# A change to a kernel

A Trainium2 kernel in raw Bass. Each change is traced through the code before it is run; then its result is given, and at the end why.

## The inputs

From the reference program:

~~~python
D_MODEL = 1024
BATCH = 1
SEQ = 1024
DEPTH = 2
CHUNK = 64
N_MIXERS = 2
N_GLA_LAYERS = (DEPTH + 1) // 2
N_SGU_LAYERS = DEPTH // 2
EPS = 1e-6
GLA_HEADS = 4
GLA_DK = D_MODEL // 2 // GLA_HEADS
GLA_DV = D_MODEL // GLA_HEADS
GLA_HK = GLA_HEADS * GLA_DK
GLA_HV = GLA_HEADS * GLA_DV
GLA_GATE_RANK = 16
GLA_TAU = 16.0
GLA_IN = 2 * GLA_HK + 2 * GLA_HV + GLA_GATE_RANK
SGU_BLOCK = 128
SGU_GROUPS = 4
SGU_FFN = 4 * D_MODEL
SGU_HALF = SGU_FFN // 2
SGU_GC = SGU_HALF // SGU_GROUPS
N_GROUPS = 4
EXPERTS_PER_GROUP = 8
N_EXPERTS = N_GROUPS * EXPERTS_PER_GROUP
TOP_K = 2
EXPERT_FF = D_MODEL // 2
ROUTE_BLOCK = 128
kernel_name = "hybrid_gla_sgu_hier_moe"
_drawn_inputs = setup_inputs
def setup_inputs(seed: int = 0) -> dict:
    key = jax.random.key(seed)
    ks = jax.random.split(key, 24)
    f32 = jnp.float32
    nrm = lambda k, shape, s: jax.random.normal(k, shape, f32) * s
    NA, NS = N_GLA_LAYERS, N_SGU_LAYERS
    return {
        "x": nrm(ks[0], (BATCH, SEQ, D_MODEL), 1.0),
        "gla_norm": 1.0 + nrm(ks[1], (NA, D_MODEL), 0.02),
        "gla_w_in": nrm(ks[2], (NA, D_MODEL, GLA_IN), D_MODEL ** -0.5),
        "gla_w_gate_up": nrm(ks[3], (NA, GLA_GATE_RANK, GLA_HK), GLA_GATE_RANK ** -0.5),
        "gla_b_gate": nrm(ks[4], (NA, GLA_HK), 0.1),
        "gla_head_g": 1.0 + nrm(ks[5], (NA, GLA_HEADS, GLA_DV), 0.02),
        "gla_w_out": nrm(ks[6], (NA, GLA_HV, D_MODEL), GLA_HV ** -0.5),
        "sgu_norm": 1.0 + nrm(ks[7], (NS, D_MODEL), 0.02),
        "sgu_w_in": nrm(ks[8], (NS, D_MODEL, SGU_FFN), D_MODEL ** -0.5),
        "sgu_ln_g": 1.0 + nrm(ks[9], (NS, SGU_HALF), 0.02),
        "sgu_ln_b": nrm(ks[10], (NS, SGU_HALF), 0.02),
        "sgu_w_s": nrm(ks[11], (NS, SGU_GROUPS, SGU_BLOCK, SGU_BLOCK), SGU_BLOCK ** -0.5),
        "sgu_b_s": 1.0 + nrm(ks[12], (NS, SGU_GROUPS, SGU_BLOCK), 0.1),
        "sgu_w_out": nrm(ks[13], (NS, SGU_HALF, D_MODEL), SGU_HALF ** -0.5),
        "moe_norm": 1.0 + nrm(ks[14], (DEPTH, D_MODEL), 0.02),
        "moe_w_group": nrm(ks[15], (DEPTH, D_MODEL, N_GROUPS), D_MODEL ** -0.5),
        "moe_b_group": nrm(ks[16], (DEPTH, N_GROUPS), 0.01),
        "moe_w_sub": nrm(ks[17], (DEPTH, N_GROUPS, D_MODEL, EXPERTS_PER_GROUP), D_MODEL ** -0.5),
        "moe_b_sub": nrm(ks[18], (DEPTH, N_GROUPS, EXPERTS_PER_GROUP), 0.01),
        "moe_w1": nrm(ks[19], (DEPTH, N_EXPERTS, D_MODEL, EXPERT_FF), D_MODEL ** -0.5),
        "moe_w3": nrm(ks[20], (DEPTH, N_EXPERTS, D_MODEL, EXPERT_FF), D_MODEL ** -0.5),
        "moe_w2": nrm(ks[21], (DEPTH, N_EXPERTS, EXPERT_FF, D_MODEL), EXPERT_FF ** -0.5),
        "final_norm": 1.0 + nrm(ks[22], (D_MODEL,), 0.02),
    }
def setup_inputs(seed=0):
    import zlib
    import numpy as np
    out = dict(_drawn_inputs(seed))
    spreads = {}
    factors = {'sgu_ln_g': 4.86,
     'sgu_ln_b': 4.296,
     'moe_b_group': 3.299,
     'moe_b_sub': 2.723,
     'final_norm': 2.816}
    for name, (base, spread) in spreads.items():
        noise = np.random.default_rng([zlib.crc32(name.encode()), seed]).standard_normal(out[name].shape)
        drawn = base * np.exp(spread * noise) if base else spread * noise
        out[name] = __import__('jax').numpy.asarray(drawn.astype(out[name].dtype))
    for name, factor in factors.items():
        out[name] = (out[name] * factor).astype(out[name].dtype)
    return out
~~~

## The kernel

This version passes the check below. Parts that the changes do not touch are left out, as marked.

~~~python
from contextlib import ExitStack
import concourse.bass as bass
from concourse import mybir
F32 = mybir.dt.float32
F32R = mybir.dt.float32r
BF16 = mybir.dt.bfloat16
I32 = mybir.dt.int32
U32 = mybir.dt.uint32
ALU = mybir.AluOpType
ACT = mybir.ActivationFunctionType
AX_X = mybir.AxisListType.X
P = 128
D = 1024
SEQ = 1024
TILES = SEQ // P
DC = D // P
# ... lines 17 to 20 left out
HEADS = 4
# ... lines 22 to 31 left out
SG = 4
SLICE = 256
SLICES = HALF // SLICE
NG = 4
NE = 8
EXPERTS = NG * NE
# ... lines 38 to 46 left out
RAW = 4
SPLIT = 2
MOE_SPLIT = 4
BLOCK = 6
AHEAD = 2
GLA_AT = 0
MOE_AT = [HEADS * 4, HEADS * 4 + EXPERTS * BLOCK + SLICES * 3]
SGU_V_AT = MOE_AT[0] + EXPERTS * BLOCK
SGU_U_AT = SGU_V_AT + SLICES
BANK = 512
# ... lines 57 to 62 left out
def build(nc, x, gla_norm, gla_w_in, gla_w_gate_up, gla_b_gate, gla_head_g, gla_w_out,
# ... lines 64 to 66 left out
    with ExitStack() as ctx:
# ... lines 68 to 70 left out
        d.h = nc.dram_tensor("h_rows", (SEQ, D), F32, kind="Internal").ap()
        d.y = nc.dram_tensor("y_rows", (ASSIGN, D), F32, kind="Internal").ap()
# ... lines 73 to 96 left out
def memory(nc, ctx):
    base = (nc.sbuf_base + 63) // 64 * 64
    top = nc.sbuf_usable_end // 32 * 32
    ctx.enter_context(nc.sbuf_tensor("slab", [P, (top - nc.sbuf_base) // 4 - 8], F32))
    at = [base]
# ... lines 102 to 110 left out
    m.x = put("x_sb", [P, TILES, D])
# ... lines 112 to 114 left out
    m.ident = put("ident", [P, P])
    m.ones = put("ones", [P, P], BF16)
    m.before = put("before", [P, P], BF16)
    m.after_f = put("after_f", [P, P])
    m.halves_f = put("halves_f", [P, HALVES])
    m.after = put("after", [P, P], F32R)
# ... lines 121 to 132 left out
    m.gain = put("gain", [P, D])
    at[0] -= 4 * D
    m.glr_t = put("glr_t", [P, SEQ])[0:RANK, :]
    m.gate = put("gate", [P, TOP, TILES])
    region = at[0]
    m.ht_hi = put("ht_hi", [P, DC, SEQ], F32R)
    m.ht_lo = put("ht_lo", [P, DC, SEQ], F32R)
    after_ht = at[0]
    m.h = put("h", [P, H_RING, D])
    after_norm = at[0]
    at[0] = after_ht
    m.z = put("z", [P, TILES, HK])
    m.logsig = put("logsig", [P, TILES, HK])
    assert at[0] >= after_norm
# ... lines 147 to 153 left out
    at[0] = after_ht
# ... lines 155 to 163 left out
    m.head_g = put("head_g", [P, DV])
    m.e_now = put("e_now", [P, CHUNKS])
    m.oss = put("oss", [P, TILES])
    m.ostd = put("ostd", [P, TILES])
    m.orstd = put("orstd", [P, TILES])
    at_o = at[0]
    at[0] = after_ht + 4 * 1024
    m.ot_hi = put("ot_hi", [P, TILES, DV], F32R)
    m.ot_lo = put("ot_lo", [P, TILES, DV], F32R)
    at[0] = top - 256 - 32
    m.e_end = put("e_end", [P, HEADS * CHUNKS])
    assert at_o <= top - 256 - 32
    at[0] = after_ht
    m.v_out = put("v_out", [P, 2, TILES, SLICE])
    at[0] = after_ht
    m.gt_hi = put("gt_hi", [P, 2, SEQ], F32R)
    m.gt_lo = put("gt_lo", [P, 2, SEQ], F32R)
    m.v_s = put("v_s", [P, TILES, SLICE])
    m.ut = put("ut", [P, 2, BANK])
    m.mix = put("mix", [P, BANK])
    m.ln_g = put("ln_g", [P, SLICE])
    m.ln_b = put("ln_b", [P, SLICE])
    m.ws_t = put("ws_t", [P, SG * P])
    m.bs = put("bs", [P, SG * P])
    m.stats = put("stats", [P, TILES, SLICES * 6])
    m.mv = put("mv", [P, TILES, 2])
# ... lines 190 to 196 stand in the diff
    m.r_hi = put("r_hi", [P, DC, ROUTES], F32R)
    m.r_lo = put("r_lo", [P, DC, ROUTES], F32R)
    m.r_bias = put("r_bias", [P, ROUTES])
    m.logit_t = put("logit_t", [ROUTES, SEQ])
    m.logit = put("logit", [P, TILES, ROUTES])
    m.glog = put("glog", [P, TILES, 8])
    m.gmax = put("gmax", [P, TILES, 8])
    m.gidx = put("gidx", [P, TILES, 8], U32)
    m.gsel = put("gsel", [P, TILES])
    m.gexp = put("gexp", [P, TILES, NG])
    m.gw = put("gw", [P, TILES])
    m.goh = put("goh", [P, TILES, NG])
    m.sel = put("sel", [P, TILES, NG, NE])
    m.chosen = put("chosen", [P, TILES, NE])
    m.cmax = put("cmax", [P, TILES, 8])
    m.cidx = put("cidx", [P, TILES, 8], U32)
    m.csel = put("csel", [P, TILES, TOP])
    m.e2 = put("e2", [P, TILES])
    m.eid = put("eid", [P, TOP, TILES])
    m.eoh = put("eoh", [P, TOP * TILES, EXPERTS])
    m.emask = put("emask", [P, TILES, EXPERTS], BF16)
    m.pre = put("pre", [P, TILES + 1, EXPERTS])
    m.rank = put("rank", [P, TILES, EXPERTS])
    m.pick = put("pick", [P, TOP * TILES, EXPERTS])
    m.rk = put("rk", [P, TOP * TILES])
    m.nov = put("nov", [P, EXPERTS])
    m.inc = put("inc", [P, 2, EXPERTS])
    m.ovb = put("ovb", [P, EXPERTS])
    m.q = put("q", [P, TOP * TILES])
    m.ovk = put("ovk", [P, TOP * TILES])
    m.t1 = put("t1", [P, TOP * TILES])
    m.tab = put("tab", [P, 3, COLS])
    m.tok_idx = put("tok_idx", [P, COLS], U32)
    m.dst_idx = put("dst_idx", [P, COLS], U32)
# ... lines 231 to 237 stand in the diff
    at[0] = region
    m.xg = put("xg", [P, 2, D])
    m.xt_hi = put("xt_hi", [P, 2, DC, P], F32R)
    m.xt_lo = put("xt_lo", [P, 2, DC, P], F32R)
    m.sil = put("sil", [P, FF])
    m.hid = put("hid", [P, FF])
    m.hidt_hi = put("hidt_hi", [P, FF], F32R)
    m.hidt_lo = put("hidt_lo", [P, FF], F32R)
    m.y = put("y", [P, 2, D])
    m.tok_col = put("tok_col", [P, 2, 8], U32)
    m.dst_col = put("dst_col", [P, 2, 8], U32)
    m.w_hi += [put(f"w_hi{k}", [P, PIECE], F32R) for k in range(SPLIT, MOE_SPLIT)]
    m.w_lo += [put(f"w_lo{k}", [P, PIECE], F32R) for k in range(SPLIT, MOE_SPLIT)]
    assert at[0] <= after_norm
    at[0] = after_norm
    m.pair = [put("pair0", [P, PAIRS[0], TOP, D])]
    m.squares = put("squares", [P, D])
    at[0] = region
    m.pair.append(put("pair1", [P, PAIRS[1], TOP, D]))
    m.o_out = put("o_out", [P, 4, D])
    assert at[0] <= after_norm
    m.tr = [ctx.enter_context(nc.psum_tensor(f"ps_tr{k}", [P, 2 * BANK], F32)) for k in range(2)]
    m.pj = [ctx.enter_context(nc.psum_tensor(f"ps_pj{k}", [P, BANK], F32)) for k in range(2)]
    m.ps = [ctx.enter_context(nc.psum_tensor(f"ps_aux{k}", [P, BANK], F32)) for k in range(2)]
    return m
def semaphores(nc, ctx):
    def sem(name):
        return ctx.enter_context(nc.semaphore(name))
    def stream(tag):
        q = Names()
        q.full = [sem(f"{tag}_raw_full{k}") for k in range(RAW)]
        q.hi, q.split = sem(f"{tag}_hi_done"), sem(f"{tag}_split_done")
# ... lines 270 to 285 left out
    s.meet = [sem(f"met_{n}") for n in ("pool", "act", "dve", "pe")]
# ... lines 287 to 294 left out
    s.step = sem("dve_step")
    s.given_back = sem("raw_given_back")
    s.routed = sem("routed")
# ... lines 298 to 308 left out
    s.ws_in, s.bn, s.v_in = sem("ws_in"), sem("v_stats"), sem("v_in")
    s.ws_tr, s.ws_masked, s.lvar, s.v_free = sem("ws_turned"), sem("ws_masked"), sem("v_variance"), sem("v_slot_free")
# ... lines 311 to 322 left out
    def __init__(self, engine, sem, at=0):
        self.engine, self.sem, self.at = engine, sem, at
# ... lines 325 to 328 left out
def meet(s, engine, me, n):
    engine.drain().then_inc(s.meet[me], 1)
    for other in range(4):
        if other != me:
            engine.wait_ge(s.meet[other], n)
def split_hi(act, m, st, b, landed, used=None, ring=SPLIT):
    act.wait_ge(st.full[b % RAW], landed)
    if used is not None:
        act.wait_ge(*used)
    act.activation(m.w_hi[b % ring][:], m.raw[:, b % RAW, :], ACT.Copy).then_inc(st.hi, 1)
def split_lo(dve, m, st, b, n, ring=SPLIT):
    dve.wait_ge(st.hi, n + 1)
    dve.tensor_tensor(m.w_lo[b % ring][:], m.raw[:, b % RAW, :], m.w_hi[b % ring][:].bitcast(F32),
                      ALU.subtract).then_inc(st.split, 1)
def wait_split(pe, st, n):
    pe.wait_ge(st.split, n + 1 + RAW)
def raw_count(i, a, b):
    return i * (a // RAW * LANDED) + (b // RAW + 1) * LANDED
# ... lines 347 to 355 left out
def sp_program(sp, m, s, d):
# ... lines 357 to 360 left out
    def slot_free(n):
        sp.wait_ge(s.w.split, n + 1)
# ... lines 363 to 399 left out
def sp_experts(sp, m, s, d, layer):
    def load(i, n, e, b):
        sp.wait_ge(s.w.split, i * (2 * BLOCK) + MOE_AT[layer] + n + 1)
        sp.dma_start(m.raw[:, n % RAW, :], expert_piece(d, layer, e, b)).then_inc(s.w.full[n % RAW], LANDED)
    def expert(i, b):
        first = AHEAD + b * BLOCK
# ... lines 406 to 411 left out
    last = EXPERTS // 2 - 1
    for k in range(AHEAD):
# ... lines 414 to 418 left out
    for k in range(4):
        load(last, AHEAD + BLOCK + k, EXPERTS - 1, 2 + k)
    ov = s.ov[layer]
    sp.wait_ge(s.routed, layer + 1)
    blocks = sp.value_load(m.ov_tab[0:1, OV:OV + 1], min_val=0, max_val=OV)
    with sp.If(blocks > 0):
        sp.wait_ge(s.w.split, MOE_AT[layer] + EXPERTS * BLOCK + RAW)
        with sp.Fori(0, blocks) as j:
            e = sp.value_load(m.ov_tab[0:1, bass.ds(j, 1)], min_val=0, max_val=EXPERTS - 1)
            for b in range(BLOCK):
                sp.wait_ge(ov.split, j * BLOCK + max(b + 1, RAW))
                sp.dma_start(m.raw[:, b % RAW, :], expert_piece(d, layer, e, b)).then_inc(ov.full[b % RAW], LANDED)
        sp.wait_ge(ov.split, blocks * BLOCK + RAW)
# ... lines 432 to 444 left out
def tile_std(act, m, s, n, t, junk):
# ... lines 446 to 449 left out
    act.activation(m.std[:, t:t + 1], m.ss[:, t:t + 1], ACT.Sqrt, scale=1.0 / D, bias=m.eps[:, 0:1]).then_inc(s.std, 1)
def tile_hi(act, m, s, n, t):
    act.wait_ge(s.n_tr, n * TILES + t + 3)
    act.activation(m.ht_hi[:, :, t * P:(t + 1) * P],
                   m.tr[t % 2][:].rearrange("p (c n) -> p c n", c=DC), ACT.Copy).then_inc(s.n_hi, 1)
# ... lines 455 to 466 left out
def norm_dve(dve, m, s, n, step, stored=None, before=None):
# ... lines 468 to 482 left out
def norm_pe(pe, m, s, n):
    with pe.Fori(0, TILES // H_RING) as i:
        for b in range(H_RING):
# ... lines 486 to 488 left out
            for c in range(DC):
                last = pe.transpose(m.tr[b % 2][:, c * P:(c + 1) * P], rows[:, c, :], m.ident[:])
# ... lines 491 to 495 left out
        last = three(pe, out, stationary(c, 0), stationary(c, 1), moving(c, 0), moving(c, 1), c == 0, c == DC - 1)
    last.then_inc(s.pj_full, 1)
def out_tile(pe, m, s, n, t, stationary):
    pe.wait_ge(s.y_used, n + 1)
    for half in range(2):
        for c in range(2):
            at = c * D + half * BANK
# ... lines 503 to 517 left out
def gates_pe(pe, m, s):
# ... lines 519 to 532 left out
    for t in range(TILES):
# ... lines 534 to 537 left out
        pe.matmul(m.ps[t % 2][:], m.after[:], log_hi, start=True, stop=False)
        pe.matmul(m.ps[t % 2][:], m.after[:], log_lo, start=False, stop=True)
# ... lines 540 to 543 left out
    for h in range(HEADS):
        last = pe.transpose(m.tr[0][:, h * CHUNKS:(h + 1) * CHUNKS], m.total[:, h * DK:(h + 1) * DK],
                            m.ident[0:CHUNKS, 0:CHUNKS])
# ... lines 547 to 550 left out
def gates_act(act, m, s):
    for g in range(2):
        act.wait_ge(s.z_mm, g + 1)
        act.activation(m.glr_t[:, g * BANK:(g + 1) * BANK], m.pj[g][0:RANK, :], ACT.Copy).then_inc(s.z_act, 1)
    for t in range(TILES):
        act.wait_ge(s.z_dve, 2 * t + 2)
        act.activation(m.logsig[:, t, :], m.logsig[:, t, :], ACT.Exp).then_inc(s.z_act, 1)
        if t == TILES // 2 - 1:
            split_hi(act, m, s.w, 0, raw_count(0, 4, 0))
# ... lines 560 to 562 left out
    for t in range(TILES + 2):
        if t < TILES:
# ... lines 565 to 567 left out
            act.activation(log_parts(m, t)[0], m.logsig[:, t, :], ACT.Copy).then_inc(s.g_hi, 1)
        if t >= 2:
            u = t - 2
            act.wait_ge(s.dec_mm, u + 1)
            act.activation(m.z[:, u, :], m.ps[u % 2][:], ACT.Exp, scale=1.0 / TAU).then_inc(s.dec_act, 1)
    act.activation(m.total, m.pj[0][0:CHUNKS, :], ACT.Copy).then_inc(s.dec_act, 1)
    act.wait_ge(s.dec_mm, TILES + 1)
    act.activation(m.e_end[:], m.tr[0][:, 0:HEADS * CHUNKS], ACT.Exp, scale=1.0 / TAU)
def gates_dve(dve, m, s, step):
# ... lines 577 to 581 left out
    split_lo(dve, m, s.w, 0, 0)
    for t in range(TILES + 1):
# ... lines 584 to 587 left out
        if t >= 1:
            hi, lo = log_parts(m, t - 1)
            dve.wait_ge(s.g_hi, t)
            dve.tensor_tensor(lo, m.logsig[:, t - 1, :], hi.bitcast(F32), ALU.subtract).then_inc(s.g_lo, 1)
# ... lines 592 to 601 left out
def heads_pe(pe, m, s):
    with pe.Fori(0, HEADS) as h:
# ... lines 604 to 616 left out
        for t in range(TILES):
            rows(4 + t, t, 1)
            if t == 0:
                pe.wait_ge(s.pj_act, first + 4 + 2)
                pe.wait_ge(s.y_used, h * TILES + 2)
                for k in range(TILES):
                    last = pe.transpose(m.tr[0][:, k * P:(k + 1) * P], m.k_t[:, k * P:(k + 1) * P], m.ident[:])
# ... lines 624 to 626 left out
        for t in range(TILES):
            pe.wait_ge(s.pj_act, first + 4 + t + 1 + 2)
            for c in range(2 * t, 2 * t + 2):
                part = slice(c % 2 * CHUNK, (c % 2 + 1) * CHUNK)
                pe.wait_ge(s.s_upd, h * CHUNKS + c + 1)
                pe.matmul(m.ps[c % 2][:, 0:DV], m.kd[part, t, :], m.v[part, t, :],
# ... lines 633 to 642 left out
        def turn(t):
# ... lines 644 to 646 left out
            for c in range(2):
                last = pe.transpose(m.ps[t % 2][:, c * P:(c + 1) * P], o[:, c, :], m.ident[:])
# ... lines 649 to 657 left out
def heads_act(act, m, s):
    def head(h, last):
# ... lines 660 to 662 left out
        for g in range(2):
            full(g)
            act.activation(m.q_t[:, g * BANK:(g + 1) * BANK], m.pj[g][:], ACT.Copy, scale=DK ** -0.5).then_inc(s.pj_act, 1)
        for g in range(2):
            full(2 + g)
            act.activation(m.k_t[:, g * BANK:(g + 1) * BANK], m.pj[g][:], ACT.Copy).then_inc(s.pj_act, 1)
        split_hi(act, m, s.w, 2, raw_count(h, 4, 2))
        for t in range(TILES):
            full(4 + t)
            act.activation(m.v[:, t, :], m.pj[t % 2][:, 0:DV], ACT.Copy).then_inc(s.pj_act, 1)
        split_hi(act, m, s.w, 3, raw_count(h, 4, 3))
# ... lines 674 to 677 left out
        for t in range(TILES):
# ... lines 679 to 681 left out
            act.activation(m.o[:, t, :], m.tr[t % 2][:, 0:DV], ACT.Copy)
# ... lines 683 to 687 left out
        for t in range(TILES):
            act.wait_ge(s.ot_tr, h * TILES + t + 1)
            act.activation(m.ot_hi[:, t, :], m.ps[t % 2][:, 0:DV], ACT.Copy).then_inc(s.ot_hi, 1)
            if t == TILES // 2:
                split_hi(act, m, s.w, 4, raw_count(h, 4, 4))
# ... lines 693 to 697 left out
        else:
            split_hi(act, m, s.w, 5, raw_count(h, 4, 5), (s.y_full, h * TILES + TILES))
    split_hi(act, m, s.w, 1, raw_count(0, 4, 1))
# ... lines 701 to 703 left out
def heads_dve(dve, m, s):
    def head(h):
        dve.wait_ge(s.head_in, h * 32 + 32)
        dve.tensor_copy(m.e_now[:], m.e_end[:, bass.ds(h * CHUNKS, CHUNKS)]).then_inc(s.e_now, 1)
        split_lo(dve, m, s.w, 2, h * 4 + GLA_AT + 2)
# ... lines 709 to 714 left out
        for c in range(CHUNKS):
            dve.wait_ge(s.u_full, h * CHUNKS + c + 1)
            dve.wait_ge(s.o_mm, h * CHUNKS + c + 1)
            if c == 0:
                dve.tensor_copy(m.state[:, 0, :], m.ps[0][:, 0:DV]).then_inc(s.s_upd, 1)
            else:
                dve.wait_ge(s.s_upd, h * CHUNKS + c + 2)
                dve.scalar_tensor_tensor(m.state[:, c % 2, :], m.state[:, (c - 1) % 2, :], m.e_now[:, c:c + 1],
                                         m.ps[c % 2][:, 0:DV], ALU.mult, ALU.add).then_inc(s.s_upd, 1)
            if c == 1:
                split_lo(dve, m, s.w, 3, h * 4 + GLA_AT + 3)
# ... lines 726 to 730 left out
        for t in range(TILES + 2):
# ... lines 732 to 737 left out
            if 1 <= t <= TILES:
                dve.wait_ge(s.ot_hi, h * TILES + t)
                dve.tensor_tensor(m.ot_lo[:, t - 1, :], m.ps[(t - 1) % 2][:, 0:DV],
                                  m.ot_hi[:, t - 1, :].bitcast(F32), ALU.subtract).then_inc(s.ot_lo, 1)
            if t == TILES - 1:
                split_lo(dve, m, s.w, 4, h * 4 + GLA_AT + 4)
            if t >= 2:
                add_rows(dve, m, s, h * TILES + t - 2, t - 2)
    split_lo(dve, m, s.w, 1, 1)
    with dve.Fori(0, HEADS - 1) as h:
        head(h)
        split_lo(dve, m, s.w, 5, h * 4 + GLA_AT + 5)
    head(HEADS - 1)
def sgu_pool(pool, m, s, d):
    pool.dma_start(m.ws[:], d.sgu_w_s[0].rearrange("g t q -> t g q")).then_inc(s.ws_in, 16)
# ... lines 753 to 756 left out
        for b in range(RAW):
            pool.wait_ge(s.pj_act, i * (RAW * TILES) + GROUPS_AT_V + TILES * (b + 1) + 2)
            pool.dma_start(d.v[:, bass.ds(i * (RAW * SLICE) + b * SLICE, SLICE)].rearrange("(t p) c -> p t c", p=P),
                           m.v_out[:, b % 2, :, :]).then_inc(s.v_st, 16)
            pool.wait_ge(s.v_st, i * (16 * RAW) + 16 * (b + 1))
            pool.sem_inc(s.v_free, 1)
    def load(j, v_only=False):
        cols = bass.ds(j * SLICE, SLICE)
        pool.dma_start(m.v_s[:], d.v[:, cols].rearrange("(t p) c -> p t c", p=P)).then_inc(s.v_in, 16)
        if not v_only:
            pool.dma_start(m.ln_g[:], d.sgu_ln_g[0][cols].partition_broadcast(P)).then_inc(s.v_in, 16)
            pool.dma_start(m.ln_b[:], d.sgu_ln_b[0][cols].partition_broadcast(P)).then_inc(s.v_in, 16)
    def scale(j):
        for half in range(2):
            part = m.v_s[:, half * TILES // 2:(half + 1) * TILES // 2, :]
            gain = m.ln_g[:].unsqueeze(1).to_broadcast([P, TILES // 2, SLICE])
            shift = m.ln_b[:].unsqueeze(1).to_broadcast([P, TILES // 2, SLICE])
            pool.wait_ge(s.ln_hat, j * 2 + half + 2)
            pool.tensor_tensor(part, part, gain, ALU.mult).then_inc(s.vn, 1)
            pool.wait_ge(s.vn, j * 4 + 2 * half + 1)
            pool.tensor_tensor(part, part, shift, ALU.add).then_inc(s.vn, 1)
    load(0, v_only=True)
    scale(0)
    with pool.Fori(1, SLICES) as j:
        pool.wait_ge(s.mix_full, j * 4)
        load(j)
        scale(j)
# ... lines 784 to 793 stand in the diff
            for t in range(TILES):
# ... lines 795 to 800 stand in the diff
            wait_split(pe, s.w, i * RAW + SGU_U_AT + 2 * b)
            vt = m.v_s[:].rearrange("p t (n c) -> p t c n", c=2)
            for q in range(5):
                half, c = q // 2, q % 2
                if q < 4:
                    project(pe, s, i * 8 + GROUPS_AT_U + 4 * b + q, m.pj[q % 2][:],
                            lambda k, part: w[part][0][:, k * SLICE:(k + 1) * SLICE].rearrange("p (n c) -> p c n", c=2)[:, c, :],
                            lambda k, part: ht[part][:, k, half * BANK:(half + 1) * BANK])
                if q >= 1:
                    half, c = (q - 1) // 2, (q - 1) % 2
                    if c == 0:
                        pe.wait_ge(s.vn, i * 8 + 4 * b + 2 * half + 2)
                    pe.wait_ge(s.mix_used, i * 8 + 4 * b + q)
                    for k in range(4):
                        last = pe.matmul(m.ps[(q - 1) % 2][:, k * P:(k + 1) * P], vt[:, half * 4 + k, c, :],
                                         m.ws_t[:, bass.ds(i * P, P)], start=True, stop=True)
                    last.then_inc(s.mix_full, 1)
            wait_split(pe, s.w, i * RAW + SGU_U_AT + 2 * b + 1)
            for t in range(TILES):
                if t % 4 == 0:
                    pe.wait_ge(s.gt_lo, i * 8 + 4 * b + t // 4 * 2 + 4)
# ... lines 822 to 829 stand in the diff
            for t in range(TILES):
                act.wait_ge(s.pj_full, i * (RAW * TILES) + GROUPS_AT_V + TILES * b + t + 1)
# ... lines 832 to 837 stand in the diff
        for q in range(4):
            half, c = q // 2, q % 2
            act.wait_ge(s.pj_full, i * 8 + GROUPS_AT_U + 4 * b + q + 1)
            act.wait_ge(s.gt_lo, i * 8 + 4 * b + q + 1)
            act.activation(m.ut[:, q % 2, :], m.pj[q % 2][:], ACT.Gelu).then_inc(s.pj_act, 1)
            act.wait_ge(s.gt, i * 8 + 4 * b + q + 1)
            act.activation(m.gt_hi[:, c, half * BANK:(half + 1) * BANK], m.ut[:, q % 2, :], ACT.Copy).then_inc(s.gt_hi, 1)
        split_hi(act, m, s.w, SGU_U_AT + 2 * b + 2, raw_count(i, 4, SGU_U_AT + 2 * b + 2))
        if last:
            for t in range(TILES):
                next_std(act, m, s, 3, HEADS + SLICES, t, m.v_s[:, 0:D // SLICE, :].rearrange("p t n -> p (t n)"))
        else:
            split_hi(act, m, s.w, SGU_U_AT + 2 * b + 3, raw_count(i, 4, SGU_U_AT + 2 * b + 3),
                     (s.y_full, i * (2 * TILES) + (HEADS + b + 1) * TILES))
    with act.Fori(0, SLICES // 2 - 1) as i:
        slice_(i, 0, False)
        slice_(i, 1, False)
    slice_(SLICES // 2 - 1, 0, False)
    slice_(SLICES // 2 - 1, 1, True)
def sgu_dve(dve, m, s, step):
    dve.wait_ge(s.ws_in, 32)
    dve.memset(m.ws[0:CHUNK, :, CHUNK:P], 0.0).then_inc(s.ws_masked, 1)
    with dve.Fori(0, SLICES // RAW) as i:
        for b in range(RAW):
            for t in range(TILES):
                dve.wait_ge(s.pj_act, i * (RAW * TILES) + GROUPS_AT_V + TILES * b + t + 1 + 2)
                dve.bn_stats(m.stats[:, t, bass.ds(i * (RAW * 6) + b * 6, 6)], m.v_out[:, b % 2, t, :]).then_inc(s.bn, 1)
            split_lo(dve, m, s.w, SGU_V_AT + b + 2, i * RAW + SGU_V_AT + b + 2)
    dve.wait_ge(s.bn, SLICES * TILES + 16)
    for t in range(TILES):
        last = dve.bn_aggr(m.mv[:, t, :], m.stats[:, t, :])
# ... lines 869 to 881 left out
    def slice_(i, b, last):
        for q in range(4):
# ... lines 884 to 886 left out
            dve.tensor_tensor(m.mix[:].rearrange("p (k t) -> p k t", k=4),
                              m.ps[q % 2][:].rearrange("p (k t) -> p k t", k=4), bias, ALU.add).then_inc(s.mix_used, 1)
            dve.wait_ge(s.mix_used, i * 8 + 4 * b + q + 3)
            dve.wait_ge(s.pj_act, i * 8 + GROUPS_AT_U + 4 * b + q + 1 + 2)
            dve.tensor_tensor(m.ut[:, q % 2, :], m.ut[:, q % 2, :], m.mix[:], ALU.mult).then_inc(s.gt, 1)
            dve.wait_ge(s.gt_hi, i * 8 + 4 * b + q + 1)
            cols = slice(half * BANK, (half + 1) * BANK)
            dve.tensor_tensor(m.gt_lo[:, c, cols], m.ut[:, q % 2, :], m.gt_hi[:, c, cols].bitcast(F32),
                              ALU.subtract).then_inc(s.gt_lo, 1)
        for t in range(TILES):
            add_rows(dve, m, s, i * (2 * TILES) + (HEADS + b) * TILES + t, t)
            if t == 1:
                split_lo(dve, m, s.w, SGU_U_AT + 2 * b + 2, i * RAW + SGU_U_AT + 2 * b + 2)
            if 2 <= t < 6 and not last:
                normalise(i * 2 + b + 1, (2 * t - 4, 2 * t - 3))
        if not last:
            split_lo(dve, m, s.w, SGU_U_AT + 2 * b + 3, i * RAW + SGU_U_AT + 2 * b + 3)
    normalise(0, range(TILES))
    with dve.Fori(0, SLICES // 2 - 1) as i:
        slice_(i, 0, False)
        slice_(i, 1, False)
    slice_(SLICES // 2 - 1, 0, False)
    slice_(SLICES // 2 - 1, 1, True)
def route_pool(pool, m, s, d, layer):
    pool.dma_start(m.r_raw[:, :, 0:NG], d.moe_w_group[layer].rearrange("(p c) g -> p c g", c=DC)).then_inc(s.r_in, 16)
    for g in range(NG):
        at = NG + g * NE
        pool.dma_start(m.r_raw[:, :, at:at + NE], d.moe_w_sub[layer][g].rearrange("(p c) e -> p c e", c=DC)).then_inc(s.r_in, 16)
# ... lines 915 to 921 stand in the diff
        for c in range(DC):
            last = three(pe, m.pj[g][0:ROUTES, :], m.r_hi[:, c, :], m.r_lo[:, c, :],
                         m.ht_hi[:, c, cols], m.ht_lo[:, c, cols], c == 0, c == DC - 1)
        last.then_inc(s.r_tr, 1)
    for g in range(2):
        pe.wait_ge(s.r_copied, layer * 2 + g + 1)
        for t in range(g * TILES // 2, (g + 1) * TILES // 2):
# ... lines 929 to 934 stand in the diff
    pe.matmul(m.ps[0][:, 0:TILES * EXPERTS], m.ones[:], flat, start=True, stop=True).then_inc(s.r_mm, 1)
    pe.wait_ge(s.masked, layer * 2 + 2)
# ... lines 937 to 952 stand in the diff
    step(dve.tensor_copy(m.r_hi[:], m.r_raw[:]))
# ... lines 954 to 959 stand in the diff
    step(dve.tensor_copy(m.glog[:, :, 0:NG], m.logit[:, :, 0:NG]))
    for t in range(TILES):
        last = dve.max(m.gmax[:, t, :], m.glog[:, t, :])
    step(last)
    for t in range(TILES):
        last = dve.max_index(m.gidx[:, t, :], m.gmax[:, t, :], m.glog[:, t, :])
    step(last)
    dve.tensor_tensor(m.gexp[:], m.glog[:, :, 0:NG], tiles(m.gmax[:, :, 0:1], TILES, NG), ALU.subtract).then_inc(s.r_act, 1)
    step(dve.tensor_copy(m.gsel[:], m.gidx[:, :, 0]))
    step(dve.tensor_tensor(m.goh[:], tiles(m.count[:, 0:NG].unsqueeze(1), TILES, NG),
                           tiles(m.gsel[:].unsqueeze(2), TILES, NG), ALU.is_equal))
    for g in range(NG):
        at = NG + g * NE
        last = dve.tensor_tensor(m.sel[:, :, g, :], m.logit[:, :, at:at + NE],
                                 tiles(m.goh[:, :, g:g + 1], TILES, NE), ALU.mult)
    step(last)
    step(dve.tensor_reduce(m.chosen[:], m.sel[:].rearrange("p t g e -> p t e g"), AX_X, ALU.add))
    for t in range(TILES):
        last = dve.max(m.cmax[:, t, :], m.chosen[:, t, :])
    step(last)
    for t in range(TILES):
        last = dve.max_index(m.cidx[:, t, :], m.cmax[:, t, :], m.chosen[:, t, :])
    step(last)
    dve.wait_ge(s.r_act, layer * 4 + 2)
    dve.tensor_tensor(m.e2[:], m.cmax[:, :, 1], m.cmax[:, :, 0], ALU.subtract).then_inc(s.r_act, 1)
    step(dve.tensor_reduce(m.gw[:], m.gexp[:], AX_X, ALU.add))
# ... lines 986 to 988 left out
        last = dve.scalar_tensor_tensor(m.eid[:, k, :], m.gsel[:], float(NE), m.csel[:, :, k], ALU.mult, ALU.add)
# ... lines 990 to 1002 left out
    for t in range(TILES):
        step(dve.tensor_tensor(m.pre[:, t + 1, :], m.pre[:, t, :], m.ps[0][:, t * EXPERTS:(t + 1) * EXPERTS], ALU.add))
    step(dve.tensor_tensor(m.rank[:], m.ps[1][:, 0:TILES * EXPERTS].rearrange("p (t e) -> p t e", t=TILES),
                           m.pre[:, 0:TILES, :], ALU.add))
    for k in range(TOP):
        last = dve.tensor_tensor(m.pick[:, k * TILES:(k + 1) * TILES, :], m.eoh[:, k * TILES:(k + 1) * TILES, :],
                                 m.rank[:], ALU.mult)
# ... lines 1010 to 1048 left out
    dve.tensor_scalar(empty, m.ps[1][:, 0:COLS], 0.0, float(NOWHERE), ALU.is_equal, ALU.mult)
    step(dve.tensor_scalar(dst, m.ps[1][:, 0:COLS], float(P), -float(P), ALU.mult, ALU.add))
    step(dve.tensor_tensor(dst, dst, m.ps[1][:, COLS:2 * COLS], ALU.add))
# ... lines 1052 to 1056 left out
    dve.drain().then_inc(s.routed, 1)
# ... lines 1058 to 1079 left out
def turn_rows(pe, m, q, i, a, b):
# ... lines 1081 to 1084 left out
    for c in range(DC):
        last = pe.transpose(m.tr[0][:, c * P:(c + 1) * P], rows[:, c, :], m.ident[:])
# ... lines 1087 to 1092 left out
        last = three(pe, m.pj[bank][:], m.xt_hi[:, slot, row, :], m.xt_lo[:, slot, row, :],
                     m.w_hi[w_slots][:, cols], m.w_lo[w_slots][:, cols], row == 0, row == DC - 1)
    last.then_inc(used, 1)
def turn_hid(pe, m, q, i, a, b):
# ... lines 1097 to 1099 left out
    for c in range(FC):
        last = pe.transpose(m.ps[0][:, c * P:(c + 1) * P], hid[:, c, :], m.ident[:])
    last.then_inc(q.ht_tr, 1)
def narrow(pe, m, q, w_slot, st, n, k, used):
    wait_split(pe, st, n)
    for half in range(2):
        for c in range(2):
            row = 2 * k + c
            at = c * D + half * BANK
# ... lines 1109 to 1112 left out
def rows_hi(act, m, q, i, a, b):
    slot = b % q.ring
    act.wait_ge(q.xt_tr, i * a + b + 1 + q.ring)
    act.activation(m.xt_hi[:, slot], m.tr[0][:].rearrange("p (c n) -> p c n", c=DC), ACT.Copy).then_inc(q.xt_hi, 1)
# ... lines 1117 to 1124 left out
def hid_hi(act, m, q, i, a, b):
    act.wait_ge(q.ht_tr, i * a + b + 1)
    act.activation(m.hidt_hi[:], m.ps[0][:], ACT.Copy).then_inc(q.ht_hi, 1)
def rows_out(act, m, q, i, a, b, count):
# ... lines 1129 to 1131 left out
    act.activation(m.y[:, slot, :], m.tr[1][:], ACT.Copy).then_inc(q.y_act, 1)
# ... lines 1133 to 1136 left out
def hid_lo(dve, m, q, i, a, b):
    dve.wait_ge(q.ht_hi, i * a + b + 1)
    dve.tensor_tensor(m.hidt_lo[:], m.ps[0][:], m.hidt_hi[:].bitcast(F32), ALU.subtract).then_inc(q.ht_lo, 1)
# ... lines 1140 to 1145 left out
    q, at = s.e, layer * EXPERTS
# ... lines 1147 to 1163 left out
def experts_pe(pe, m, s, layer):
    q, at = s.e, layer * EXPERTS
    def w_piece(i, n):
        return i * (2 * BLOCK) + MOE_AT[layer] + n, n % MOE_SPLIT
    def x_w1(i, b, k):
# ... lines 1169 to 1171 left out
        n, slot = w_piece(i, (b - 1) * BLOCK + AHEAD + 2 + k if b > 0 else k)
        wide(pe, m, q, slot, s.w, n, k, b % 2, 0, q.used)
    def expert(i, b, w1=True, turn=True):
        first = AHEAD + b * BLOCK
# ... lines 1176 to 1195 left out
    last = EXPERTS // 2 - 1
# ... lines 1197 to 1199 left out
    expert(last, 0, turn=False)
    expert(last, 1, w1=False, turn=False)
    def body(j):
# ... lines 1203 to 1207 left out
        for k in range(4):
            wide(pe, m, oq, k % MOE_SPLIT, st, j * BLOCK + k, k % 2, 0, k // 2, oq.used)
        turn_hid(pe, m, oq, j, 1, 0)
        pe.wait_ge(oq.ht_lo, j + 2)
        for k in range(2):
            narrow(pe, m, oq, k % MOE_SPLIT, st, j * BLOCK + 4 + k, k, oq.used)
    overflow(pe, m, body)
def experts_act(act, m, s, layer):
    q, at = s.e, layer * EXPERTS
    base = layer * EXPERTS * BLOCK
    def used(i, n):
        return i * (2 * BLOCK) + base + n + 1
    def hi(i, n):
        last_use = (q.used, used(i, n - MOE_SPLIT)) if n >= MOE_SPLIT else None
        split_hi(act, m, s.w, n, raw_count(i, 2 * BLOCK, MOE_AT[layer] + n), last_use, MOE_SPLIT)
    def expert(i, b, w1=True, turn=True):
        first = AHEAD + b * BLOCK
        if w1:
            hi(i, first + 4)
            hi(i, first + 5)
        hid_hi(act, m, q, i, 2, at + b)
        if w1:
            hi(i, first + 6)
            hi(i, first + 7)
            silu(act, m, q, used(i, first + 3))
            hi(i, first + 8)
        if turn:
            rows_hi(act, m, q, i, 2, at + b + 2)
# ... lines 1236 to 1244 stand in the diff
    rows_hi(act, m, q, 0, 2, at + 1)
    last = EXPERTS // 2 - 1
    with act.Fori(0, last) as i:
        for b in range(2):
            expert(i, b)
    expert(last, 0, turn=False)
    expert(last, 1, w1=False, turn=False)
    def body(j):
        act.wait_ge(q.used, (layer + 1) * EXPERTS * BLOCK)
        act.wait_ge(q.y_free, (layer + 1) * EXPERTS + 2)
        oq, st = s.oe[layer], s.ov[layer]
        for k in range(MOE_SPLIT):
            split_hi(act, m, st, k, ov_count(j, k), (oq.y_act, j + 1), MOE_SPLIT)
        rows_hi(act, m, oq, j, 1, 0)
        for k in range(MOE_SPLIT, BLOCK):
            split_hi(act, m, st, k, ov_count(j, k), (oq.used, j * BLOCK + k - MOE_SPLIT + 1), MOE_SPLIT)
        silu(act, m, oq, j * BLOCK + 2)
        hid_hi(act, m, oq, j, 1, 0)
        rows_out(act, m, oq, j, 1, 0, (j + 1) * BLOCK)
    overflow(act, m, body)
def experts_dve(dve, m, s, layer):
    q, at = s.e, layer * EXPERTS
    base = layer * EXPERTS * BLOCK
    def lo(i, n):
        split_lo(dve, m, s.w, n, i * (2 * BLOCK) + MOE_AT[layer] + n, MOE_SPLIT)
    def expert(i, b, w1=True, turn=True):
        first = AHEAD + b * BLOCK
        if w1:
            lo(i, first + 4)
        gate_hid(dve, m, q, i, 2, at + b, i * (2 * BLOCK) + base + first + 2)
        if w1:
            lo(i, first + 5)
        hid_lo(dve, m, q, i, 2, at + b)
        if w1:
            lo(i, first + 6)
            lo(i, first + 7)
            lo(i, first + 8)
        if turn:
# ... lines 1283 to 1291 stand in the diff
    last = EXPERTS // 2 - 1
    with dve.Fori(0, last) as i:
        for b in range(2):
            expert(i, b)
    expert(last, 0, turn=False)
    expert(last, 1, w1=False, turn=False)
    def body(j):
        oq, st = s.oe[layer], s.ov[layer]
        for k in range(MOE_SPLIT):
            split_lo(dve, m, st, k, j * BLOCK + k, MOE_SPLIT)
        rows_lo(dve, m, oq, j, 1, 0)
        for k in range(MOE_SPLIT, BLOCK):
            split_lo(dve, m, st, k, j * BLOCK + k, MOE_SPLIT)
        gate_hid(dve, m, oq, j, 1, 0, j * BLOCK + 4)
        hid_lo(dve, m, oq, j, 1, 0)
    overflow(dve, m, body)
def sum_load(pool, m, s, d, layer, t):
    ring = PAIRS[layer]
    if t >= ring:
        pool.wait_ge(s.sum, (layer * TILES + t - ring + 1) * TOP)
    pool.dma_start(m.pair[layer][:, t % ring, :, :], d.y.rearrange("(k t p) n -> t p k n", k=TOP, p=P)[t]) \
        .then_inc(s.pair_in[t % ring], 16)
def sum_tile(dve, m, s, layer, t):
    slot = t % PAIRS[layer]
    before = TILES // PAIRS[0] if layer == 1 and slot < PAIRS[0] else 0
    dve.wait_ge(s.pair_in[slot], 16 * (before + t // PAIRS[layer] + 1))
    for k in range(TOP):
# ... lines 1319 to 1321 left out
def pool_program(pool, m, s, d):
# ... lines 1323 to 1328 left out
    step = Chain(pool, s.const_step)
    for t in (m.ident, m.halves_f):
        step(pool.memset(t[:], 0.0))
    step(pool.affine_select(out=m.ident[:], in_=m.ident[:], compare_op=ALU.not_equal, fill=1.0, base=0,
# ... lines 1333 to 1339 left out
    step(pool.affine_select(out=m.count[:], in_=m.count[:], compare_op=ALU.is_ge, fill=0.0, base=-1,
                            pattern=[[1, P]], channel_multiplier=-1))
    step(pool.tensor_copy(m.before[:], m.count[:]))
    step(pool.affine_select(out=m.after_f[:], in_=m.after_f[:], compare_op=ALU.is_ge, fill=0.0, base=-1,
                            pattern=[[-1, P]], channel_multiplier=1))
# ... lines 1345 to 1348 left out
    step(pool.iota(m.row_i[:], pattern=[[1, 1]], base=0, channel_multiplier=1))
    step(pool.tensor_copy(m.count[:], m.count_i[:]))
    step(pool.tensor_copy(m.block[:], m.block_i[:]))
    pool.tensor_copy(m.row[:], m.row_i[:]).then_inc(s.const, 1)
    gates_load(pool, m, s, d)
    gates_pool(pool, m, s, d)
    meet(s, pool, 0, 1)
    load_gain(pool, m, s, d.moe_norm[0])
    heads_pool(pool, m, s, d)
    meet(s, pool, 0, 2)
    moe_pool(pool, m, s, d, 0, 1, 2, d.sgu_norm[0])
    for t in range(TILES):
        sum_load(pool, m, s, d, 0, t)
    meet(s, pool, 0, 5)
    load_gain(pool, m, s, d.moe_norm[1])
    sgu_pool(pool, m, s, d)
    meet(s, pool, 0, 6)
    moe_pool(pool, m, s, d, 1, 3, 6, d.final_norm)
    for t in range(PAIRS[1]):
        sum_load(pool, m, s, d, 1, t)
    for t in range(TILES):
        if t + PAIRS[1] < TILES:
            sum_load(pool, m, s, d, 1, t + PAIRS[1])
        pool.wait_ge(s.fin, t + 1)
        pool.dma_start(d.out[0, t * P:(t + 1) * P, :], m.o_out[:, t % 4, :]).then_inc(s.out[t % 4], 16)
    for k in range(4):
        pool.wait_ge(s.out[k], 16 * TILES // 4)
# ... lines 1376 to 1381 stand in the diff
    pe.sem_inc(s.n_tr, 2)
    pe.sem_inc(s.o_mm, 2)
    pe.sem_inc(s.e.xt_tr, 2)
    for k in range(2):
        pe.sem_inc(s.oe[k].xt_tr, 1)
    pe.wait_ge(s.const, 2)
    norm_pe(pe, m, s, 0)
    gates_pe(pe, m, s)
    meet(s, pe, 3, 1)
    heads_pe(pe, m, s)
    meet(s, pe, 3, 2)
    moe_pe(pe, m, s, 0, 1, 2)
    norm_pe(pe, m, s, 2)
    meet(s, pe, 3, 5)
    sgu_pe(pe, m, s)
    meet(s, pe, 3, 6)
# ... lines 1398 to 1405 stand in the diff
    act.sem_inc(s.pj_act, 2)
    act.sem_inc(s.o_evac, 2)
    act.sem_inc(s.e.sil, 1)
    act.sem_inc(s.e.y_act, 1)
    for k in range(2):
        act.sem_inc(s.oe[k].sil, 1)
        act.sem_inc(s.oe[k].y_act, 1)
    act.wait_ge(s.const, 1)
    def came(t):
        if t % (TILES // X_LOADS) == 0:
            act.wait_ge(s.x_in[t * X_LOADS // TILES], 16)
    for t in range(TILES):
        came(t)
        tile_std(act, m, s, 0, t, m.logsig[:, TILES - 2:, :].rearrange("p t n -> p (t n)"))
    norm_act(act, m, s, 0)
    gates_act(act, m, s)
    meet(s, act, 1, 1)
    heads_act(act, m, s)
    meet(s, act, 1, 2)
    moe_act(act, m, s, 0, 1, 2)
    meet(s, act, 1, 5)
    sgu_act(act, m, s)
    meet(s, act, 1, 6)
# ... lines 1429 to 1436 stand in the diff
        for k in range(2):
            split_hi(act, m, s.w, SGU_V_AT + k, raw_count(0, 4, SGU_V_AT + k))
    for t in range(TILES + 2):
        if t < TILES:
            act.wait_ge(s.sum, (layer * TILES + t + 1) * TOP)
            tile_std(act, m, s, n + 1, t, m.squares[:])
        if layer == 0 and t >= 2:
            tile_hi(act, m, s, n + 1, t - 2)
def dve_program(dve, m, s, d):
    step = Chain(dve, s.step)
    dve.sem_inc(s.w.split, RAW)
    dve.sem_inc(s.og, TILES)
    for sem in (s.n_lo, s.s_upd, s.y_used, s.ot_lo, s.mix_used, s.gt_lo):
        dve.sem_inc(sem, 2)
    dve.sem_inc(s.bn, 16)
    for q in (s.e, *s.oe):
        for sem in (q.xt_lo, q.hid, q.ht_lo):
            dve.sem_inc(sem, 1)
    for k in range(2):
        dve.sem_inc(s.ov[k].split, RAW)
    norm_dve(dve, m, s, 0, step)
    dve.wait_ge(s.gin, 32)
    step(dve.tensor_copy(m.glr_hi[:], m.glr_raw[:]))
    dve.tensor_tensor(m.glr_lo[:], m.glr_raw[:], m.glr_hi[:].bitcast(F32), ALU.subtract).then_inc(s.z_g, 1)
    gates_dve(dve, m, s, step)
    meet(s, dve, 2, 1)
    heads_dve(dve, m, s)
    meet(s, dve, 2, 2)
    moe_dve(dve, m, s, step, 0, 1, 2)
    for k in range(2):
        split_lo(dve, m, s.w, SGU_V_AT + k, SGU_V_AT + k)
    norm_dve(dve, m, s, 2, step, before=lambda t: sum_tile(dve, m, s, 0, t))
    meet(s, dve, 2, 5)
    sgu_dve(dve, m, s, step)
    meet(s, dve, 2, 6)
    moe_dve(dve, m, s, step, 1, 3, 6)
    for t in range(TILES + 1):
        if t < TILES:
            sum_tile(dve, m, s, 1, t)
        if t >= 1:
            u = t - 1
            if u >= 4:
                dve.wait_ge(s.out[u % 4], 16 * (u // 4))
# ... lines 1480 to 1487 stand in the diff
        "sgu_w_in", "sgu_ln_g", "sgu_ln_b", "sgu_w_s", "sgu_b_s", "sgu_w_out", "moe_norm", "moe_w_group",
        "moe_b_group", "moe_w_sub", "moe_b_sub", "moe_w1", "moe_w3", "moe_w2", "final_norm"]
def kernel(**inputs):
    import numpy as np
    import concourse.bacc as bacc
    from concourse.bass_utils import run_bass_kernel_spmd
    nc = bacc.Bacc("TRN2", target_bir_lowering=False, num_devices=1)
    arrays, args = {}, []
    for name in _INS:
        a = np.ascontiguousarray(inputs[name])
        arrays[f"in_{name}_dram"] = a
        args.append(nc.dram_tensor(f"in_{name}_dram", a.shape, mybir.dt.from_np(a.dtype), kind="ExternalInput").ap())
    args.append(nc.dram_tensor("out_dram", (1, SEQ, D), F32, kind="ExternalOutput").ap())
    build(nc, *args)
    r = run_bass_kernel_spmd(nc, [arrays], core_ids=[0])
    return r.results[0]["out_dram"]
~~~

## The check

Each version is built for the chip and then run in the instruction-level simulator with its race detector on. The run must end, and the outputs must be finite and agree with the reference within bounds. A version can fail by a data race, a semaphore race, a deadlock, NaN or inf, wrong values, a read of memory that it has not written, or a refusal by the build. The simulator fills memory that was never written with NaN and refuses most reads of bytes that still belong to an earlier tile.

## Change 1, to the kernel above

~~~diff
--- before.py
+++ after.py
@@ -190,7 +190,6 @@
     m.lstd = put("lstd", [P, TILES])
     m.lrstd = put("lrstd", [P, TILES])
     m.lshift = put("lshift", [P, TILES])
-    at[0] = after_norm
     m.ws = put("ws", [P, SG, P])
     at[0] = after_norm
     m.r_raw = put("r_raw", [P, DC, ROUTES])
@@ -231,7 +230,7 @@
     m.ovx = put("ovx", [P, OV, EXPERTS])
     m.ovf = put("ovf", [P, OV + 1])
     m.ov_tab = put("ov_tab", [P, OV + 1], I32)
-    at[0] = after_ht
+    at[0] = region + 8 * D
     m.rowoh = put("rowoh", [P, TOP * TILES, P], BF16)
     m.coloh = put("coloh", [P, TOP * TILES, COLS], BF16)
     m.colval = put("colval", [P, TOP * TILES, 2, COLS], BF16)
@@ -784,10 +783,6 @@
 def sgu_pe(pe, m, s):
     ht = [m.ht_hi, m.ht_lo]
     w = [m.w_hi, m.w_lo]
-    pe.wait_ge(s.ws_masked, 1)
-    for g in range(SG):
-        last = pe.transpose(m.ps[0][:, g * P:(g + 1) * P], m.ws[:, g, :], m.ident[:])
-    last.then_inc(s.ws_tr, 1)
     with pe.Fori(0, SLICES // RAW) as i:
         for b in range(RAW):
             wait_split(pe, s.w, i * RAW + SGU_V_AT + b)
@@ -795,6 +790,10 @@
                 project(pe, s, i * (RAW * TILES) + GROUPS_AT_V + b * TILES + t, m.pj[t % 2][:, 0:SLICE],
                         lambda c, part: ht[part][:, c, t * P:(t + 1) * P],
                         lambda c, part: w[part][b % 2][:, c * SLICE:(c + 1) * SLICE])
+    pe.wait_ge(s.ws_masked, 1)
+    for g in range(SG):
+        last = pe.transpose(m.ps[0][:, g * P:(g + 1) * P], m.ws[:, g, :], m.ident[:])
+    last.then_inc(s.ws_tr, 1)
     gt = [m.gt_hi, m.gt_lo]
     with pe.Fori(0, SLICES // 2) as i:
         for b in range(2):
@@ -822,8 +821,6 @@
                 out_tile(pe, m, s, i * (2 * TILES) + (HEADS + b) * TILES + t, t,
                          lambda c, part: gt[part][:, c, t * P:(t + 1) * P])
 def sgu_act(act, m, s):
-    act.wait_ge(s.ws_tr, 1)
-    act.activation(m.ws_t[:], m.ps[0][:], ACT.Copy)
     with act.Fori(0, SLICES // RAW) as i:
         for b in range(RAW):
             act.wait_ge(s.v_free, i * RAW + b + 1)
@@ -832,6 +829,8 @@
                 act.wait_ge(s.bn, i * (RAW * 8) + 8 * b + t + 1)
                 act.activation(m.v_out[:, b % 2, t, :], m.pj[t % 2][:, 0:SLICE], ACT.Gelu).then_inc(s.pj_act, 1)
             split_hi(act, m, s.w, SGU_V_AT + b + 2, raw_count(i, 4, SGU_V_AT + b + 2))
+    act.wait_ge(s.ws_tr, 1)
+    act.activation(m.ws_t[:], m.ps[0][:], ACT.Copy)
     act.wait_ge(s.lvar, 1)
     act.activation(m.lstd[:], m.mv[:, :, 1], ACT.Sqrt, bias=m.eps[:, 0:1]).then_inc(s.lvar, 1)
     def slice_(i, b, last):
@@ -915,7 +914,7 @@
     pool.dma_start(m.r_bias[:, 0:NG], d.moe_b_group[layer].partition_broadcast(P)).then_inc(s.r_in, 16)
     pool.dma_start(m.r_bias[:, NG:ROUTES], d.moe_b_sub[layer].rearrange("g e -> (g e)").partition_broadcast(P)).then_inc(s.r_in, 16)
 ROUTER_LOADS = 16 * (NG + 3)
-def route_pe(pe, m, s, layer):
+def route_pe(pe, m, s, layer, met):
     pe.wait_ge(s.r_lo, layer + 1)
     for g in range(2):
         cols = slice(g * BANK, (g + 1) * BANK)
@@ -929,6 +928,7 @@
             last = pe.transpose(m.ps[0][:, t * ROUTES:(t + 1) * ROUTES], m.logit_t[:, t * P:(t + 1) * P],
                                 m.ident[0:ROUTES, 0:ROUTES])
     last.then_inc(s.r_mm, 1)
+    meet(s, pe, 3, met + 1)
     pe.wait_ge(s.masked, layer * 2 + 1)
     flat = m.emask[:].rearrange("p t e -> p (t e)")
     pe.matmul(m.ps[1][:, 0:TILES * EXPERTS], m.before[:], flat, start=True, stop=True)
@@ -937,16 +937,19 @@
     for a in range(TOP * TILES):
         last = pe.matmul(m.ps[1][:, 0:2 * COLS], m.rowoh[:, a, :], m.colval[:, a, :, :].rearrange("p v c -> p (v c)"), start=(a == 0), stop=(a == TOP * TILES - 1))
     last.then_inc(s.r_mm, 1)
-def route_act(act, m, s, layer):
+def route_act(act, m, s, layer, met):
     split_hi(act, m, s.w, 1, raw_count(0, 4, MOE_AT[layer] + 1))
     for g in range(2):
         act.wait_ge(s.r_tr, layer * 2 + g + 1)
         act.activation(m.logit_t[:, g * BANK:(g + 1) * BANK], m.pj[g][0:ROUTES, :], ACT.Copy).then_inc(s.r_copied, 1)
+    meet(s, act, 1, met + 1)
+    for k in range(AHEAD, MOE_SPLIT):
+        split_hi(act, m, s.w, k, raw_count(0, 4, MOE_AT[layer] + k), None, MOE_SPLIT)
     act.wait_ge(s.r_act, layer * 4 + 1)
     act.activation(m.gexp[:], m.gexp[:], ACT.Exp).then_inc(s.r_act, 1)
     act.wait_ge(s.r_act, layer * 4 + 3)
     act.activation(m.e2[:], m.e2[:], ACT.Exp).then_inc(s.r_act, 1)
-def route_dve(dve, m, s, layer, step):
+def route_dve(dve, m, s, layer, step, met):
     def tiles(ap, *shape):
         return ap.to_broadcast([P, *shape])
     dve.wait_ge(s.r_in, (layer + 1) * ROUTER_LOADS)
@@ -954,6 +957,7 @@
     dve.tensor_tensor(m.r_lo[:], m.r_raw[:], m.r_hi[:].bitcast(F32), ALU.subtract).then_inc(s.r_lo, 1)
     step(dve.memset(m.glog[:], -3.0e38))
     split_lo(dve, m, s.w, 1, MOE_AT[layer] + 1)
+    meet(s, dve, 2, met + 1)
     dve.wait_ge(s.r_mm, layer * 3 + 1)
     step(dve.tensor_tensor(m.logit[:], m.ps[0][:, 0:TILES * ROUTES].rearrange("p (t r) -> p t r", t=TILES),
                            tiles(m.r_bias[:].unsqueeze(1), TILES, ROUTES), ALU.add))
@@ -1236,9 +1240,7 @@
         if w1:
             hi(i, first + 9)
         rows_out(act, m, q, i, 2, at + b, used(i, first + (5 if w1 else 3)))
-    hi(0, 2)
     rows_hi(act, m, q, 0, 2, at)
-    hi(0, 3)
     hi(0, 4)
     silu(act, m, q, used(0, 1))
     hi(0, 5)
@@ -1283,9 +1285,8 @@
             rows_lo(dve, m, q, i, 2, at + b + 2)
         if w1:
             lo(i, first + 9)
-    lo(0, 2)
+    dve.wait_ge(s.w.split, MOE_AT[layer] + MOE_SPLIT + RAW)
     rows_lo(dve, m, q, 0, 2, at)
-    lo(0, 3)
     lo(0, 4)
     lo(0, 5)
     rows_lo(dve, m, q, 0, 2, at + 1)
@@ -1376,6 +1377,9 @@
 def moe_pool(pool, m, s, d, layer, n, met, next_gain):
     store_rows(pool, m, s, d, n, layer)
     meet(s, pool, 0, met + 1)
+    for k in range(AHEAD, MOE_SPLIT):
+        split_lo(pool, m, s.w, k, MOE_AT[layer] + k, MOE_SPLIT)
+    pool.wait_ge(s.routed, layer + 1)
     experts_pool(pool, m, s, d, layer, next_gain)
     meet(s, pool, 0, met + 2)
 def pe_program(pe, m, s, d):
@@ -1398,8 +1402,7 @@
     moe_pe(pe, m, s, 1, 3, 6)
 def moe_pe(pe, m, s, layer, n, met):
     norm_pe(pe, m, s, n)
-    route_pe(pe, m, s, layer)
-    meet(s, pe, 3, met + 1)
+    route_pe(pe, m, s, layer, met)
     experts_pe(pe, m, s, layer)
     meet(s, pe, 3, met + 2)
 def act_program(act, m, s, d):
@@ -1429,8 +1432,7 @@
     moe_act(act, m, s, 1, 3, 6)
 def moe_act(act, m, s, layer, n, met):
     norm_act(act, m, s, n)
-    route_act(act, m, s, layer)
-    meet(s, act, 1, met + 1)
+    route_act(act, m, s, layer, met)
     experts_act(act, m, s, layer)
     meet(s, act, 1, met + 2)
     if layer == 0:
@@ -1480,8 +1482,7 @@
             tile_scale(dve, m, s, 4, u, m.o_out[:, u % 4, :], s.fin, step)
 def moe_dve(dve, m, s, step, layer, n, met):
     norm_dve(dve, m, s, n, step, layer)
-    route_dve(dve, m, s, layer, step)
-    meet(s, dve, 2, met + 1)
+    route_dve(dve, m, s, layer, step, met)
     experts_dve(dve, m, s, layer)
     meet(s, dve, 2, met + 2)
 _INS = ["x", "gla_norm", "gla_w_in", "gla_w_gate_up", "gla_b_gate", "gla_head_g", "gla_w_out", "sgu_norm",
~~~

### Trace

1. The diff, hunk by hunk.
 - `m.ws` loses its reset to `after_norm` and now follows `lshift`.
 - `rowoh`, `coloh` and `colval` start at `region + 8 * D` instead of `after_ht`.
 - `sgu_pe`: the four `ws` transposes into `ps[0]` and `ws_tr` move behind the V loop.
 - `sgu_act`: the copy `ps[0]` to `ws_t` moves behind the V loop, before `lstd`.
 - `route_pe`, `route_act`, `route_dve`: meet `met + 1` moves inside routing. ACT then splits high pieces 2 and 3.
 - `experts_act` and `experts_dve` lose pieces 2 and 3. DVE gains a wait on `s.w.split`.
 - `moe_pool`: Pool does `split_lo` for pieces 2 and 3, then waits on `routed`.
 - `moe_*` callers pass `met` and drop their own meet.

2. Byte map from `region`. `ht_hi` is 8*1024*4 = 32768 and `ht_lo` the same, so `after_ht` = 65536. In the expert layout: `xg` 0..8192, `xt_hi` ..16384, `xt_lo` ..24576, `sil`, `hid`, `hidt_hi`, `hidt_lo` ..32768, `y` ..40960, the two columns ..41088. A piece is 1024*512/128/2 = 2048 floats = 8192 bytes. So `w_hi[2]` starts at 41088, `w_hi[3]` at 49280, `w_lo[2]` at 57472, and `w_lo[3]` covers 65664..73856. `w_lo[3]` crosses `after_ht`, where `rowoh` used to be.

3. Does the new `rowoh` place meet something live? It starts at 8192. `rowoh` is 16*128*2 = 4096, and the other two are 96*COLS bytes together. `ps[1][:, 0:2 * COLS]` in one bank gives COLS <= 256; `COLS` is 48, so the end is below 41088. The extra weight slots are not touched.

4. The bytes were `ht_hi` (and perhaps `ht_lo`). PE reads these in the router matmuls, then the logit transposes, then `meet(s, pe, 3, met + 1)` with a drain. DVE writes `rowoh` only after its own meet, which waits for PE. That closes the overwrite. `glog`, `r_hi` and `r_lo`, written before the meet, are past `after_norm`.

5. Are `xg` or `xt_hi` written while PE still reads `rowoh`? PE's last matmul increments `r_mm`. DVE reads `ps[1]`, drains and increments `routed`, and `pool.wait_ge(s.routed, layer + 1)` precedes `experts_pool` with its gather. `rows_hi` waits on `xt_tr`, which PE raises after turning gathered rows. Every overwrite follows the read.

6. PSUM after the early meet. `pj` is read by ACT into `logit_t` before ACT's meet. `tr` belongs to the norm, also before. DVE reads `ps[0]` and `ps[1]` in routing after the meet. PE writes `ps[0]` again in `turn_hid`, which needs `hid` from DVE's `gate_hid`, later in DVE's program than routing. `tr[0]` and `pj` are next written from gathered rows, behind `routed`. No bank pair is left open.

7. Piece counts, layer 0: MOE_AT = 16. DVE's `split_lo` for piece 17 gives split 18 + 4 = 22, before DVE's meet. Pool waits `st.hi` >= 19 and 20 and raises split to 23 and 24. DVE waits `MOE_AT[layer] + MOE_SPLIT + RAW` = 24, then does piece 20. Layer 1: 16 + 192 + 24 = 232, a multiple of 4, so raw slots are k and DVE waits for 240.

8. Two engines now increment `s.w.split`. Can a wait be met by either? DVE's increment to 22 precedes its meet, which Pool waits on. Pool's two are followed by DVE's wait for 24. The increments form one total order, so SP, PE and DVE waits have one meaning.

9. `raw_count(0, 4, MOE_AT[layer] + k)` equals the old `raw_count(0, 12, ...)`, since i = 0. The old `last_use` was None for n < 4, as now. The indices 2 and 3 with ring 4 choose `w_hi[2]` and `w_hi[3]`.

10. Could ACT block in the inserted splits while DVE waits on `r_act`? Piece 18's load waits split >= 19 and piece 19's waits >= 20; both are already reached at 22. SP joins no meet. SP's lines 406 to 418 are partly left out, but the printed waits show no cycle.

11. Meet cycle: before the meet, PE needs ACT's `r_copied`; ACT needs `r_tr`; DVE needs piece 17's high part; all are issued before those engines' meets. Pool meets after `store_rows`. Each engine keeps one meet per number.

12. Pool's new operands: `raw` and `w_hi`, `w_lo`, all SBUF, tensor_tensor subtract with an F32R output. The Trainium skill's GPSIMD reference bars PSUM. It also warns that consecutive Pool instructions are not ordered across cores: each core works on its own 16 partitions, and the two splits use different buffers. Neither reads the other's output.

13. `w_lo[3]` overlies `h` slots 0 and 1. PE's reads end before its meet. The rows leave by DMA in `store_rows`, whose completion waits are left out. Pool's write follows `store_rows` and the meet. In the passing code DVE wrote `rowoh` on the same slot even before the meet, so some completion wait existed. Which engine holds it is not shown. This stays a small open risk.

14. SGU space. From `after_ht`: 8192*3 + 4096 + 2048 + 1024*2 + 2048*2 + 1536 + 64 + 96 = 38560; `ws` adds 2048, giving 40608. `top` and the constants are partly left out, so the total cannot be formed. Growth is 2 KiB.

15. Why `ws` moved: with a ring of four, `after_norm` is `after_ht` + 16384, exactly `v_s`. `load(0, v_only=True)` could land while PE still reads `ws`. At 38560 it overlaps no printed SGU buffer, and `v_out` ends at 16384. The DMA comes after Pool's meet 5, so old `pair` data is dead.

16. `ws_t` and `ps[0]`: is the copy finished before PE's first mix matmul (q = 1, `ps[0]`)? `mix_used` is prefilled to 2 and gives no order. But `pe.wait_ge(s.vn, ...)` needs 2, from Pool's `scale(0)`, which needs `ln_hat`, from `normalise`, which uses the deviation ACT computes after the copy. ACT is strict FIFO, and its `lvar` increment comes on completion of the later activation. The chain orders both. DVE lines 869 to 881 are left out; they must wait on that `lvar` to read `lstd`.

17. Deadlock there: ACT waits `ws_tr`; PE raises it after the V loop, needing only `ws_masked` and V projections whose ACT partners precede the wait. It ends.

18. Weighing: the riskiest access is Pool's write of `w_lo[3]` over `h`, and next to it `rowoh` over `ht_hi`, closed by `meet(s, dve, 2, met + 1)`. The remaining doubts are unseen space and store waits. No printed line produces a failure, so the forecast is a pass.

Verdict before the run: it passes the check (chance of passing: 77 in 100).

### Result

The version passed the check.

## Why change 1 passed

A near version failed with a data race:

~~~text
RaceCondition: Single-core race (core 0)
WRITE(v_s_105) without proper synchronization with prior op READ(ws_117) which is PE instruction #7111, but this WRITE is only synchronized with PE instructions through #7110. The current op is SDMA packets on SWDGE queue 0 (qPoolDynamic) engines 0,1,2,3,4,5,6,7,8,9,10,11,12,13,14,15 (#122 on engine 0).
Prior Instruction I-8064 :  PE Matmult wait:S[ws_masked]>=1 out=[dt.float32@ps_aux0_set:[[512, 128], [1, 128]]] in=[dt.float32@ident_55_set:[[128, 128], [1, 128]], dt.float32@ws_117_set:[[512, 128], [1, 128]]] start_tensor_calc=True stop_tensor_calc=True is_transpose=True tile_size=(128, 128) tile_position=(0, 0) 
[cut]
~~~

From that version to this one:

~~~diff
--- before.py
+++ after.py
@@ -191,5 +191,4 @@
     m.lrstd = put("lrstd", [P, TILES])
     m.lshift = put("lshift", [P, TILES])
-    at[0] = after_norm
     m.ws = put("ws", [P, SG, P])
     at[0] = after_norm
~~~

The easiest break is `ws` against the first V load. The change moves the `ws` transposes behind PE's V loop. Before that, ACT waited `s.ws_tr` ahead of its first V activation, and Pool's V stores wait on `s.pj_act`, so `load(0, v_only=True)` followed the transposes. Now Pool's chain reaches only PE's last V projection, and the load may run beside the transposes.

What keeps it right is placement. With `at[0] = after_norm` gone, `m.ws` follows `m.lshift`, at `after_ht` + 38560 to 40608. `v_s` occupies 16384 to 24576, so the unordered DMA and reads share no bytes.

The near version kept that reset, the only differing line. Its message names the pair: the SWDGE write of `v_s_105` against the read of `ws_117` by PE instruction #7111, a transpose waiting on `ws_masked`, with synchronisation only through #7110. Likely #7110 ends the V loop. The overlap puts `after_norm` inside `v_s`, or less than 2048 bytes below it.

The deciding rule, that an unordered DMA write and engine read in SBUF race only on shared bytes, is borne out by the two runs, which differ in the placement of `ws` alone; the placement comes from the code. The later `ws_t` copy is likely ordered through `lvar`, `ln_hat` and `vn`. The chip was not run.

The trace in hindsight. Step 15 decided it and foresaw the near version's race. Its "ring of four" rests on the unprinted `H_RING`; the message supports it, since rings of 2 or 8 would give no overlap.

Step 2 is false in "`w_lo[3]` crosses `after_ht`": `w_lo[2]`, 57472 to 65664, crosses 65536, and `w_lo[3]` lies wholly above. Step 13 is false in "overlies `h` slots 0 and 1": ending at 73856, `w_lo[3]` also covers 128 bytes of slot 2, which starts at 73728.

Steps 4 (the `rowoh` writes), 10, 13, 14 and 16 lean on left-out lines. The pass settles, for the simulator, the store waits, the space, the `ws_t` order and the build's acceptance of Pool's F32R subtract. Step 18 ranked `w_lo[3]` and `rowoh` above `ws`.

To carry over. When reads of a buffer are moved past a loop whose semaphore chain used to order them before a DMA, check whether that DMA's destination overlays the buffer, comparing byte ranges from the layout.
